# A change to a kernel

A Trainium2 kernel in raw Bass. Each change is traced through the code before it is run; then its result is given, and at the end why.

## The inputs

From the reference program:

~~~python
D_MODEL = 1024
BATCH = 1
SEQ = 512
DEPTH = 1
CHUNK = 64
D_SSM = D_MODEL // 2
SSM_GROUP = 16
N_GROUPS = D_SSM // SSM_GROUP
STATE = 64
N_HEADS = 8
HEAD_DIM = 64
D_ATTN = N_HEADS * HEAD_DIM
D_IN = D_SSM + 3 * D_ATTN
D_FF = 4 * D_MODEL
Q_BLOCK = 128
EPS = 1e-6
DT_MIN = 1e-3
DT_MAX = 1e-1
DEPTH_2 = 2
PLE_DIM = 256
N_MIXERS = 2
GLA_HEADS = 4
GLA_KEY_DIM = D_MODEL // 2
GLA_VAL_DIM = D_MODEL
GLA_DK = GLA_KEY_DIM // GLA_HEADS
GLA_DV = GLA_VAL_DIM // GLA_HEADS
GLA_GATE_RANK = 16
GLA_GATE_NORMALIZER = 16.0
GLA_CHUNK = 64
GLA_IN = 2 * GLA_KEY_DIM + 2 * GLA_VAL_DIM + GLA_GATE_RANK
FOX_HEADS = 16
FOX_WIDTH = D_MODEL
FOX_HD = FOX_WIDTH // FOX_HEADS
FOX_BLOCK = 128
FOX_IN = 4 * FOX_WIDTH + FOX_HEADS
N_GLA = (DEPTH_2 + 1) // 2
N_FOX = DEPTH_2 // 2
_drawn_inputs = setup_inputs
def setup_inputs(seed=0):
    out = dict(first_inputs(seed))
    for name, value in second_inputs(seed + 1).items():
        if name != "x":
            out[name + "_2"] = value
    return out
def setup_inputs(seed=0):
    import zlib
    import numpy as np
    out = dict(_drawn_inputs(seed))
    spreads = {}
    factors = {'norm_mix': 4.43,
     'A_re': 200.0,
     'A_im': 2.676,
     'log_dt': 2.805,
     'B_re': 3.722,
     'B_im': 3.753,
     'C_re': 3.796,
     'C_im': 3.806,
     'b_glu': 8.0,
     'b_gate': 8.0,
     'norm_mlp': 2.819,
     'norm_mixer_2': 2.876,
     'gla_o_norm_2': 5.788,
     'fox_q_norm_2': 8.0,
     'fox_k_norm_2': 8.0,
     'ple_norm_2': 200.0,
     'final_norm_2': 20.519}
    for name, (base, spread) in spreads.items():
        noise = np.random.default_rng([zlib.crc32(name.encode()), seed]).standard_normal(out[name].shape)
        drawn = base * np.exp(spread * noise) if base else spread * noise
        out[name] = __import__('jax').numpy.asarray(drawn.astype(out[name].dtype))
    for name, factor in factors.items():
        out[name] = (out[name] * factor).astype(out[name].dtype)
    return out
~~~

## The kernel

This version passes the check below. Parts that the changes do not touch are left out, as marked.

~~~python
from contextlib import ExitStack
import concourse.bass as bass
import concourse.mybir as mybir
import numpy as np
F32 = mybir.dt.float32
F32R = mybir.dt.float32r
U32 = mybir.dt.uint32
ALU = mybir.AluOpType
ACT = mybir.ActivationFunctionType
AX = mybir.AxisListType
P = 128
T = 512
D = 1024
DC = D // P
TT = T // P
DH = 512
HC = DH // P
# ... lines 18 to 26 left out
TWO_PI = float(np.nextafter(np.float32(2 * np.pi), np.float32(0)))
# ... lines 28 to 38 left out
U_F = U_PLE0 + 5
U_FOX = U_F + 1
# ... lines 41 to 45 left out
DONE = [0]
# ... lines 47 to 65 left out
KB_AT = {0: 0, 1: 512, 3: 896, 2: 1024}
QB_AT = {3: 0, 2: 512, 0: 896, 1: 1024}
# ... lines 68 to 71 left out
    def do(self, ins):
        ins.then_inc(self.sem, 1)
        self.n += 1
    def sync(self):
        self.eng.wait_ge(self.sem, self.base + self.n)
# ... lines 77 to 82 left out
def build(nc, wstream, xT, pT, vecs_d, cst_d, s5p_d, cpad_d, wa2_d, outT):
    ctx = ExitStack()
    with ctx:
# ... lines 86 to 90 left out
        uhi = sb("uhi", [P, DC, T], F32R)
        ulo = sb("ulo", [P, DC, T], F32R)
# ... lines 93 to 96 left out
        ident = sb("ident", [P, P])
# ... lines 98 to 108 left out
        eps_b, one_b, halfpi_b, zero_b = (biases[:, k:k + 1] for k in range(4))
# ... lines 110 to 115 left out
        with scope() as m:
            ys = sb("ys", [P, HC, T], F32, m)
            ya = sb("ya", [P, HC, T], F32, m)
            with scope() as e:
# ... lines 120 to 126 left out
                vT = sb("vT", [P, T], F32, e)
# ... lines 128 to 144 left out
                    s5b = sb("s5b", [P, 6, 512], F32, s)
                with scope() as s:
                    vhi = sb("vhi", [P, TT, P], F32R, s)
                    vlo = sb("vlo", [P, TT, P], F32R, s)
# ... lines 149 to 151 left out
                    cosT = sb("cosT", [P, 4, T], F32, s)
                    sinT = sb("sinT", [P, 4, T], F32, s)
# ... lines 154 to 174 left out
        with scope() as m:
# ... lines 176 to 202 left out
            with scope() as s:
                fl = sb("fl", [16, 3, T], F32, s)
                nchi = sb("nchi", [16, T], F32R, s)
                nclo = sb("nclo", [16, T], F32R, s)
                cmhi = sb("cmhi", [16, T], F32R, s)
                cmlo = sb("cmlo", [16, T], F32R, s)
                gq8 = sb("gq8", [P, 1], F32, s)
                qk = sb("qk", [P, 2, T], F32, s)
# ... lines 211 to 216 left out
                fvT = sb("fvT", [P, T], F32, s)
                fvhi = sb("fvhi", [P, TT, P], F32R, s)
                fvlo = sb("fvlo", [P, TT, P], F32R, s)
# ... lines 220 to 225 left out
        ps = ctx.enter_context(nc.psum_tensor("ps", [P, 8, 512], F32))
# ... lines 227 to 238 left out
        block_done = sem("block_done")
# ... lines 240 to 247 left out
        B_ready, BT_done = sem("s5_B_scaled"), sem("s5_B_transposed")
        bs_ready, nim_ready = sem("s5_B_staged"), sem("s5_C_ready")
        q_hi, qk_ready, vT_ready, uch_ready = sem("qk_hi"), sem("qk_ready"), sem("vT_ready"), sem("u_ssm_ready")
        v_tr, v_hi, v_ready = sem("v_transposed"), sem("v_hi"), sem("v_ready")
        phase_ready, table_ready = sem("s5_phase"), sem("s5_tables")
        bu_done, bu_used, z5_done, rot_out, y5_done, ys_done = (sem("s5_" + n) for n in (
# ... lines 254 to 256 left out
        w_hi, w_ready, pv_done, ya_done = sem("att_w_hi"), sem("att_w_ready"), sem("att_out"), sem("att_stored")
# ... lines 258 to 271 left out
        qk_copy, qk_sq, qk_ss, fy_done, qk_n, fq_hi, fq_ready = (sem("fox_" + n) for n in (
            "qk", "squares", "sums", "guess", "qk_normed", "qk_hi", "qk_ready"))
        fvT_ready, g_copy, fv_tr, fv_hi, fv_ready = (sem("fox_" + n) for n in ("vT", "g", "v_transposed", "v_hi", "v_ready"))
        cm_ready, fz_done, max_done, exp_done, p_done, pt_done, pt_hi, pt_ready, fpv_done, fo_done = (
# ... lines 276 to 309 left out
        def _(pool):
# ... lines 311 to 317 left out
            def mixer(i, last=False):
                for p in range(4):
# ... lines 320 to 325 left out
                    nc.gpsimd.tensor_tensor(rout2[:, :, :], zst[:, :, :],
                                            sinT[:, p, :].unsqueeze(1).to_broadcast([P, 2, T]),
                                            ALU.mult).then_inc(rot_out, 1)
# ... lines 329 to 348 left out
        def _(pe):
            def three(out, lh, ll, rh, rl_, start, stop=False, done=None):
                nc.tensor.matmul(out, lh, rh, start=start, stop=False, skip_group_check=True)
                nc.tensor.matmul(out, lh, rl_, start=False, stop=False, skip_group_check=True)
                mm = nc.tensor.matmul(out, ll, rh, start=False, stop=stop, skip_group_check=True)
                if done is not None:
                    mm.then_inc(done, 1)
            def gemm(n, slot, blocks, cols, hi, lo, by_k=False, k_wait=None):
                pe.wait_ge(lo_done, n + 1)
                wh = whi[:, slot, :].rearrange("p (k c) -> p k c", c=cols)
                wl = wlo[:, slot, :].rearrange("p (k c) -> p k c", c=cols)
                def step(b, k):
                    col, w0, kc, x0, bank = b
                    three(ps[:, bank, :], wh[:, w0 + k, col:col + P], wl[:, w0 + k, col:col + P],
                          hi[:, x0 + k, :], lo[:, x0 + k, :], k == 0, k == kc - 1,
                          block_done if k == kc - 1 else None)
                if by_k:
                    for k in range(blocks[0][2]):
                        if k_wait is not None:
                            k_wait(k)
                        for b in blocks:
                            step(b, k)
                else:
                    for b in blocks:
                        for k in range(b[2]):
# ... lines 374 to 379 stand in the diff
                for c in range(DC):
                    pe.wait_ge(sq_done, 8 * j + c + 1)
                    nc.tensor.matmul(ps[:, SS_BANK[j], :], ones[:, :], sq[:, c % 2, :], start=(c == 0),
                                     stop=(c == DC - 1)).then_inc(ss_done, 1)
            def s5_prepare():
                pe.wait_ge(B_ready, 2)
                pe.wait_ge(cst_sem, 16 * N_CST)
                for r in range(2):
                    for c in range(HC):
                        mm = nc.tensor.transpose(ps[:, 5 + r, c * P:(c + 1) * P], s5b[:, 2 + r, c * P:(c + 1) * P],
                                                 ident[:, :])
# ... lines 391 to 396 stand in the diff
                        pe.wait_ge(bu_used, i * 4 + p)
                    pe.wait_ge(bs_ready, i + 1)
                    pe.wait_ge(uch_ready, i + 1)
# ... lines 400 to 402 left out
                                     stop=True).then_inc(bu_done, 1)
# ... lines 404 to 410 stand in the diff
                    for kb in range(TT):
                        out = zf[:, KB_AT[kb]:KB_AT[kb] + T - kb * P]
                        keys = slice(kb * P, (kb + 1) * P)
                        three(out, qkhi[rows, 1, keys], qklo[rows, 1, keys], qkhi[rows, 0, kb * P:],
                              qklo[rows, 0, kb * P:], kb != 3)
                        mm = nc.tensor.matmul(out[:, 0:P], identr[:, :], keymaskr[:, :], start=False, stop=False,
                                              skip_group_check=True)
                    mm.then_inc(z_done, 1)
                def log_weights(hh):
                    pe.wait_ge(l_ready, i * 2 + (hh + 1))
                    for kb in range(TT):
                        for kc in range(kb, TT):
# ... lines 423 to 425 left out
                            for part in (athi, atlo):
                                mm = nc.tensor.matmul(zf[:, at:at + n], lhs[:, :], part[:, KB_AT[kc]:KB_AT[kc] + n],
                                                      start=False, stop=False, skip_group_check=True)
                    mm.then_inc(tri_done, 1)
                def weigh_values(hh):
                    pe.wait_ge(w_ready, i * 2 + (hh + 1))
                    for kb in range(TT):
                        n = T - kb * P
                        three(ps[:, Z0, kb * P:], vhi[:, kb, :], vlo[:, kb, :], athi[:, KB_AT[kb]:KB_AT[kb] + n],
                              atlo[:, KB_AT[kb]:KB_AT[kb] + n], kb == 0, kb == TT - 1,
                              pv_done if kb == TT - 1 else None)
                def y(p):
                    pe.wait_ge(rot_out, i * 4 + (p + 1))
                    pe.wait_ge(nim_ready, i + 1)
                    pairs = [(Cs[:, p, 0, :], rout1[:, 0, :]), (Cs[:, p, 0, :], rout2[:, 1, :]),
                             (Cs[:, p, 1, :], rout2[:, 0, :]), (Cn[:, p, :], rout1[:, 1, :])]
# ... lines 442 to 474 stand in the diff
                pe.wait_ge(sig_evac, 2)
                gemm(n + 2, (n + 2) % 2, two(0), 256, uhi, ulo)
                pe.wait_ge(sig_evac, 4)
                gemm(n + 3, (n + 3) % 2, two(2), 256, uhi, ulo)
                pe.wait_ge(ys_done, HC)
                pe.wait_ge(y_ready, HC)
                gemm(n + 4, (n + 4) % 2, [(m * P, 0, HC, 0, 4 + m) for m in range(4)], 512, yhi, ylo)
# ... lines 482 to 485 left out
                def gemm_up(k, blocks, bank):
# ... lines 487 to 489 left out
                    for m in range(2):
                        for b, (xh, xl) in enumerate(((yhi, ylo), (ahi, alo))):
                            for kk in range(HC):
                                w = b * HC + kk
                                three(ps[:, bank + 2 * m + b, :], wh[:, w, m * P:(m + 1) * P], wl[:, w, m * P:(m + 1) * P],
                                      xh[:, kk, :], xl[:, kk, :], kk == 0, kk == HC - 1,
                                      block_done if kk == HC - 1 else None)
# ... lines 497 to 514 left out
                gemm(n, n % 2, two(4), 256, mhi, mlo, True, lambda k: pe.wait_ge(mg_ready, k + 1))
# ... lines 516 to 520 left out
            def ff(i):
                for q in range(2):
# ... lines 523 to 527 left out
                    first = u_wait(1)
# ... lines 529 to 541 left out
            def gla_head(i, last=False):
# ... lines 543 to 554 left out
                for t in range(TT):
                    mm = nc.tensor.transpose(ps[:, 4, t * P:(t + 1) * P], kdec[:, t * P:(t + 1) * P], ident[:, :])
# ... lines 557 to 585 left out
                for dv in range(2):
                    pe.wait_ge(gsq_done, i * 2 + (dv + 1))
                    mm = nc.tensor.matmul(ps[:, 4, :], ones[:, :], gsq[:, dv, :], start=(dv == 0), stop=(dv == 1))
                mm.then_inc(gss_mm, 1)
            def residual_gemm(n, added, k_wait):
                for b in range(4):
                    if b >= 2:
                        pe.wait_ge(h_added, added + 2 * (b - 1))
                    gemm(n + b, (n + b) % 2, two(2 * (b % 2)), 256, uhi, ulo, b == 0, k_wait if b == 0 else None)
            def gate_gemm(n):
                for b in range(4):
                    if b >= 2:
                        pe.wait_ge(g_evac, 2 * (b - 1))
                    gemm(n + b, (n + b) % 2, two(2 * (b % 2)), 256, uhi, ulo)
            def ple_proj(layer, n):
# ... lines 601 to 604 left out
                for m in range(DC):
                    if m >= 3:
                        pe.wait_ge(pp_done, 8 * layer + m - 2)
                    for k in range(2):
                        three(ps[:, 4 + m % 3, :], wh[:, k, m * P:(m + 1) * P], wl[:, k, m * P:(m + 1) * P], pehi[:, k, :],
                              pelo[:, k, :], k == 0, k == 1, block_done if k == 1 else None)
            def ple_gate(layer, n, j):
                for b in range(4):
                    if b >= 2:
                        pe.wait_ge(sg_done, 8 * layer + 2 * (b - 1))
                    gemm(n + b, (n + b) % 2, two(2 * (b % 2)), 256, uhi, ulo, b == 0, u_wait(j) if b == 0 else None)
            TB = 5
            tf = flat[:, TB * 512:TB * 512 + NZ]
            def fox_qk_sums(i):
                pe.wait_ge(qk_sq, i + 1)
# ... lines 620 to 625 stand in the diff
                        pe.wait_ge(fq_ready, i + 1)
                    pe.wait_ge(cm_ready, i * 2 + (hh + 1))
                    rows = slice(64 * hh, 64 * hh + 64)
                    for qb in range(TT - 1, -1, -1):
                        n = (qb + 1) * P
                        out = zf[:, QB_AT[qb]:QB_AT[qb] + n]
                        toks = slice(qb * P, (qb + 1) * P)
                        three(out, fqhi[rows, 0, toks], fqlo[rows, 0, toks], fqhi[rows, 1, 0:n], fqlo[rows, 1, 0:n],
                              qb != 0)
                        for part in (cmhi, cmlo):
                            nc.tensor.matmul(out, onesr[0:16, :], part[:, 0:n], start=False, stop=False,
                                             skip_group_check=True)
                        mm = nc.tensor.matmul(out[:, n - P:n], identr[:, :], querymaskr[:, :], start=False, stop=False,
                                              skip_group_check=True)
                    mm.then_inc(fz_done, 1)
                def transpose_probs(hh):
                    pe.wait_ge(p_done, i * 2 + (hh + 1))
                    if hh == 0:
                        pe.wait_ge(fv_ready, i + 1)
                    else:
                        pe.wait_ge(fo_done, i * 2 + 1)
                    for qb in range(TT):
                        for kb in range(qb + 1):
                            at = KB_AT[kb] + (qb - kb) * P
                            mm = nc.tensor.transpose(tf[:, at:at + P], pr[:, QB_AT[qb] + kb * P:QB_AT[qb] + (kb + 1) * P],
                                                     ident[:, :])
                    mm.then_inc(pt_done, 1)
                def weigh_values(hh):
                    pe.wait_ge(pt_ready, i * 2 + (hh + 1))
                    for kb in range(TT):
                        n = T - kb * P
# ... lines 657 to 686 stand in the diff
            mixer(HC - 1, True)
# ... lines 688 to 694 left out
            gemm(U_GLA, U_GLA % 2, two(0), 256, uhi, ulo)
# ... lines 696 to 704 left out
            gemm(U_F, U_F % 2, [(0, 0, DC, 0, 0)], 256, uhi, ulo, True, u_wait(5))
            pe.wait_ge(f_evac, 1)
            gemm(U_FOX, U_FOX % 2, two(0), 256, uhi, ulo)
# ... lines 708 to 713 stand in the diff
            residual_gemm(U_FOXO, 88, lambda k: pe.wait_ge(gated, 8 + k + 1))
# ... lines 715 to 719 left out
        def _(act):
            own = Chain(act, act_own)
            A = nc.scalar.activation
            def copy(out, in_, scale=1.0):
                return A(out, in_, ACT.Copy, scale=scale)
            def split_hi(n, slot, parity_turn, done_before=None):
                act.wait_ge(landed[slot], parity_turn * 16 + 16)
                if done_before is not None:
                    act.wait_ge(block_done, done_before)
                copy(whi[:, slot, :], wraw[:, slot, :]).then_inc(hi_done, 1)
            def split_static(n):
                if n < NU:
                    split_hi(n, n % 2, n // 2, DONE[n - 1] if n >= 2 else None)
            def rsqrt_guess(out, tmp, sums, mean, ln_done, done, turn):
                A(tmp, sums, ACT.Ln, bias=eps_b, scale=mean).then_inc(ln_done, 1)
                act.wait_ge(ln_done, turn)
                A(out, tmp, ACT.Exp, scale=-0.5).then_inc(done, 1)
            def norm(j, h_wait, keep=False):
                for c in range(DC):
# ... lines 739 to 741 left out
                    A(sq[:, c % 2, :], h[:, c, :], ACT.Square).then_inc(sq_done, 1)
                act.wait_ge(ss_done, 8 * j + 8)
                rsqrt_guess(rs_y[:, :], rs_ln[:, :], ps[:, SS_BANK[j], :], 1.0 / D, ln_done, y_done, j + 1)
                if not keep:
                    u = NORM_U[j]
                    for c in range(DC):
                        act.wait_ge(un_done, 8 * u + c + 1)
                        copy(uhi[:, c, :], un[:, c % 2, :]).then_inc(u_hi, 1)
            def s5_prepare():
                act.wait_ge(par_in, 32)
                A(s5p[:, 3, :], s5p[:, 2, :], ACT.Exp).then_inc(s5_exp, 1)
                act.wait_ge(s5_arg, 1)
                A(s5p[:, 6, :], s5p[:, 4, :], ACT.Exp).then_inc(s5_exp, 1)
                act.wait_ge(s5_arg, 2)
                A(s5p[:, 14, :], s5p[:, 12, :], ACT.Sin, scale=TWO_PI).then_inc(s5_trig, 1)
                own.do(A(s5p[:, 13, :], s5p[:, 12, :], ACT.Abs))
                own.sync()
                A(s5p[:, 15, :], s5p[:, 13, :], ACT.Sin, scale=-TWO_PI, bias=halfpi_b).then_inc(s5_trig, 1)
            def s5_stage():
                act.wait_ge(BT_done, 1)
                own.do(copy(BT[:, :, 0, :], ps[:, 5, :].rearrange("p (c n) -> p c n", c=HC)))
                own.do(copy(BT[:, :, 1, :], ps[:, 6, :].rearrange("p (c n) -> p c n", c=HC)))
                own.sync()
                copy(Bs[:, :, :], BT[:, 0, :, :]).then_inc(bs_ready, 1)
            Z0 = 2
            zf = flat[:, Z0 * 512:Z0 * 512 + NZ]
            def evac_qk(i):
# ... lines 769 to 790 stand in the diff
                    own.sync()
                    own.do(A(att[:, :], att[:, :], ACT.Exp, scale=-1.0))
                    own.sync()
                    A(att[:, :], att[:, :], ACT.Ln, bias=one_b).then_inc(l_done, 1)
                def weights(hh):
                    act.wait_ge(sp_done, i * 2 + (hh + 1))
                    copy(athi[:, :], att[:, :]).then_inc(l_hi, 1)
                    act.wait_ge(tri_done, i * 2 + (hh + 1))
# ... lines 799 to 819 stand in the diff
                    act.wait_ge(ys_done, c + 1)
                    own.do(A(ys[:, c, :], ys[:, c, :], ACT.Gelu_apprx_tanh))
                own.sync()
                for c in range(HC):
                    copy(yhi[:, c, :], ys[:, c, :]).then_inc(ye_hi, 1)
                act.wait_ge(ya_done, 2 * HC)
                for c in range(HC):
                    copy(ahi[:, c, :], ya[:, c, :]).then_inc(ye_hi, 1)
                def gates(unit, branch, m):
                    for b in range(2):
                        act.wait_ge(block_done, DONE[unit] + b + 1)
                        A(gate[:, branch, m % 4 + b, :], ps[:, 2 * branch + b, :], ACT.Sigmoid,
                          bias=vec("b_gate", DC * branch + m + b)).then_inc(sig_evac, 1)
# ... lines 833 to 835 left out
                for m in range(4):
                    act.wait_ge(block_done, DONE[n + 4] + m + 1)
                    if m >= 2:
                        act.wait_ge(y2_done, m - 1)
                    A(glu[:, m % 2, :], ps[:, 4 + m, :], ACT.Sigmoid, bias=vec("b_glu", m)).then_inc(sig_evac, 1)
                split_static(n + 6)
                for m in range(HC):
                    act.wait_ge(y2_done, m + 1)
                    copy(yhi[:, m, :], ys[:, m, :]).then_inc(ye_hi, 1)
                def sums_hi(unit, m0):
                    for m in range(m0, m0 + 2):
                        act.wait_ge(mg_done, m + 1)
                        copy(mhi[:, m, :], mg[:, m % 2, :]).then_inc(mg_hi, 1)
# ... lines 849 to 926 left out
            def gate_evac(n):
                for b in range(4):
                    for k in range(2):
                        act.wait_ge(block_done, DONE[n + b] + k + 1)
                        copy(gr[:, 2 * b + k, :], ps[:, 2 * (b % 2) + k, :]).then_inc(g_evac, 1)
                    split_static(n + b + 2)
            def gated_out(turn):
                act.wait_ge(g_evac, 8) if turn == 0 else act.wait_ge(g_copy, FOX_PAIRS)
                for c in range(DC):
                    A(gr[:, c, :], gr[:, c, :], ACT.Silu).then_inc(silu_done, 1)
                for c in range(DC):
                    act.wait_ge(prod_done, 8 * turn + c + 1)
                    copy(uhi[:, c, :], og[:, c, :]).then_inc(gated_hi, 1)
# ... lines 940 to 942 left out
            def ple_split(layer):
                act.wait_ge(pe_sem, 16 * layer + 16)
                for k in range(2):
                    copy(pehi[:, k, :], pe_in[:, k, :]).then_inc(pe_hi, 1)
            def ple_evac(layer, n):
                for m in range(DC):
                    act.wait_ge(block_done, DONE[n] + m + 1)
                    copy(pp[:, m, :], ps[:, 4 + m % 3, :]).then_inc(pp_done, 1)
                split_static(n + 2)
            def ple_gate(layer, n):
                for b in range(4):
                    for k in range(2):
                        m = 2 * b + k
                        act.wait_ge(block_done, DONE[n + b] + k + 1)
                        if m >= 2:
                            act.wait_ge(h_added, 80 + 16 * layer + m - 1)
                        A(sg[:, m % 2, :], ps[:, 2 * (b % 2) + k, :], ACT.Sigmoid).then_inc(sg_done, 1)
                    split_static(n + b + 2)
            tf = flat[:, 5 * 512:5 * 512 + NZ]
            def fox_prepare():
                act.wait_ge(block_done, DONE[U_F + 1])
                own.do(A(fl[:, 0, :], ps[0:16, 0, :], ACT.Identity, bias=vecs[0:16, VEC["fox_b_f"]:VEC["fox_b_f"] + 1]))
                own.sync()
                A(fl[:, 1, :], fl[:, 0, :], ACT.Abs).then_inc(f_evac, 1)
                act.wait_ge(f_evac, 1)
                own.do(A(fl[:, 1, :], fl[:, 1, :], ACT.Exp, scale=-1.0))
                own.sync()
# ... lines 970 to 993 stand in the diff
                        n = (qb + 1) * P
                        e = A(pr[:, QB_AT[qb]:QB_AT[qb] + n], zf[:, QB_AT[qb]:QB_AT[qb] + n], ACT.Exp,
                              bias=nmax[:, qb:qb + 1], accum_out=rsum[:, qb:qb + 1])
# ... lines 997 to 1000 left out
                def probs_hi(hh):
                    act.wait_ge(pt_done, i * 2 + (hh + 1))
                    copy(pthi[:, :], tf).then_inc(pt_hi, 1)
                def store(hh):
                    act.wait_ge(fpv_done, i * 2 + (hh + 1))
                    rows = slice(64 * hh, 64 * hh + 64)
# ... lines 1007 to 1023 stand in the diff
            act.wait_ge(x_in, 16)
# ... lines 1025 to 1027 left out
            split_static(0)
            split_static(1)
# ... lines 1030 to 1038 stand in the diff
                own.leave(HC - 1)
            mixer(HC - 1, True)
# ... lines 1041 to 1048 left out
            act.wait_ge(block_done, DONE[U_GLA + 1])
# ... lines 1050 to 1061 left out
            norm(4, h_from_adds(72))
            ple_gate(0, U_PLE0 + 1)
# ... lines 1064 to 1073 stand in the diff
                fox(i)
                own.leave(FOX_PAIRS - 1)
# ... lines 1076 to 1085 left out
        def _(dve):
            own = Chain(dve, dve_own)
            V = nc.vector
            def split_lo(n, slot):
                dve.wait_ge(hi_done, n + 1)
                V.tensor_tensor(wlo[:, slot, :], wraw[:, slot, :], whi[:, slot, :], ALU.subtract).then_inc(lo_done, 1)
            def split_static(n):
                if n < NU:
                    split_lo(n, n % 2)
# ... lines 1095 to 1106 left out
            def norm(j, gain):
                norm_scale(j)
                u = NORM_U[j]
                def lo(c):
                    dve.wait_ge(u_hi, 8 * u + c + 1)
                    V.tensor_tensor(ulo[:, c, :], un[:, c % 2, :], uhi[:, c, :], ALU.subtract).then_inc(u_ready, 1)
# ... lines 1113 to 1131 left out
            def s5_prepare():
# ... lines 1133 to 1151 left out
                TTp(r[12], r[18], r[19], ALU.subtract).then_inc(s5_arg, 1)
# ... lines 1153 to 1169 left out
                own.do(TTp(r[22], r[22], r[23], ALU.subtract))
# ... lines 1171 to 1183 left out
                TTp(b(2), b(2), b(4), ALU.subtract).then_inc(B_ready, 1)
                TTp(b(3), b(3), b(5), ALU.add).then_inc(B_ready, 1)
# ... lines 1186 to 1192 stand in the diff
                step(V.tensor_tensor(a, a, b, ALU.subtract))
                step(V.scalar_tensor_tensor(a, tvec[:, :], lo_s, a, ALU.mult, ALU.add))
                step(V.tensor_scalar(b, a, ROUND, ROUND, ALU.add, ALU.subtract))
                V.tensor_tensor(cosT[:, p, :], a, b, ALU.subtract).then_inc(phase_ready, 1)
            Z0, S0 = 2, 5
            zf = flat[:, Z0 * 512:Z0 * 512 + NZ]
            def evac_qk(i):
                dve.wait_ge(q_hi, i * 2 + 1)
                V.scalar_tensor_tensor(qklo[:, 0, :], ps[:, 0, :], 0.125, qkhi[:, 0, :], ALU.mult,
# ... lines 1202 to 1221 stand in the diff
                def softplus(hh):
                    dve.wait_ge(l_done, i * 2 + (hh + 1))
                    V.scalar_tensor_tensor(att[:, :], zf, 0.0, att[:, :], ALU.max, ALU.add).then_inc(sp_done, 1)
                def fail_lo(hh):
                    dve.wait_ge(l_hi, i * 2 + (hh + 1))
                    V.tensor_tensor(atlo[:, :], att[:, :], athi[:, :], ALU.subtract).then_inc(l_ready, 1)
# ... lines 1228 to 1251 stand in the diff
                if not last:
                    split_lo(i * 2 + 5, 1)
            def merge():
                n = U_MERGE
                for c in range(2 * HC):
                    dve.wait_ge(ye_hi, c + 1)
                    dst, src, hi = ((ylo, ys, yhi), (alo, ya, ahi))[c // HC]
                    V.tensor_tensor(dst[:, c % HC, :], src[:, c % HC, :], hi[:, c % HC, :], ALU.subtract).then_inc(y_ready, 1)
# ... lines 1260 to 1265 left out
                for m in range(HC):
                    dve.wait_ge(ye_hi, 2 * HC + m + 1)
                    V.tensor_tensor(ylo[:, m, :], ys[:, m, :], yhi[:, m, :], ALU.subtract).then_inc(y_ready, 1)
                def up(unit, m0, bank):
                    for m in range(m0, m0 + 2):
                        b = bank + 2 * (m - m0)
                        for br in range(2):
                            dve.wait_ge(block_done, DONE[unit] + 2 * (m - m0) + br + 1)
# ... lines 1274 to 1280 left out
                        if m > m0:
                            for mm in (m - 1, m):
                                dve.wait_ge(mg_hi, mm + 1)
                                V.tensor_tensor(mlo[:, mm, :], mg[:, mm % 2, :], mhi[:, mm, :],
                                                ALU.subtract).then_inc(mg_ready, 1)
# ... lines 1286 to 1398 left out
            def gated_out(turn):
# ... lines 1400 to 1402 left out
                for c in range(DC):
                    dve.wait_ge(gated_hi, 8 * turn + c + 1)
                    V.tensor_tensor(ulo[:, c, :], og[:, c, :], uhi[:, c, :], ALU.subtract).then_inc(gated, 1)
            def ple_split(layer):
                for k in range(2):
                    dve.wait_ge(pe_hi, 2 * layer + k + 1)
                    V.tensor_tensor(pelo[:, k, :], pe_in[:, k, :], pehi[:, k, :], ALU.subtract).then_inc(pe_ready, 1)
# ... lines 1410 to 1419 left out
            def fox_prepare():
# ... lines 1421 to 1424 left out
                step(V.tensor_tensor(fl[:, 0, :], fl[:, 1, :], fl[:, 2, :], ALU.subtract))
# ... lines 1426 to 1428 left out
                step(V.tensor_tensor(nclo[:, :], fl[:, 2, :], nchi[:, :], ALU.subtract))
            def fox_qk_norm(i):
                dve.wait_ge(fln_done, i + 1)
                own.do(V.tensor_scalar(f_half[:, :, :], ps[:, Z0:Z0 + 2, :], 0.5 / 64, 0.5 * EPS, ALU.mult, ALU.add))
                dve.wait_ge(fy_done, i + 1)
                newton(f_y[:, :, :], f_half[:, :, :], f_ln[:, :, :], f_y[:, :, :])
# ... lines 1435 to 1447 stand in the diff
                        n = (qb + 1) * P
# ... lines 1449 to 1462 left out
                            own.do(r)
# ... lines 1464 to 1484 stand in the diff
                V.tensor_copy(dst[:, :], cst_in[:, k, :]).then_inc(consts_ready, 1)
            V.tensor_copy(identr[:, :], ident[:, :]).then_inc(consts_ready, 1)
            dve.wait_ge(bias_ready, 1)
            norm(0, "norm_mix")
            split_static(0)
            split_static(1)
# ... lines 1491 to 1497 stand in the diff
                own.leave(HC - 1)
# ... lines 1499 to 1523 left out
            norm(5, "norm_mixer1")
# ... lines 1525 to 1531 stand in the diff
                fox(i)
# ... lines 1533 to 1574 left out
    for hh in range(GLA_H):
# ... lines 1576 to 1659 left out
~~~

## The check

Each version is built for the chip and then run in the instruction-level simulator with its race detector on. The run must end, and the outputs must be finite and agree with the reference within bounds. A version can fail by a data race, a semaphore race, a deadlock, NaN or inf, wrong values, a read of memory that it has not written, or a refusal by the build. The simulator fills memory that was never written with NaN and refuses most reads of bytes that still belong to an earlier tile. The race detector takes semaphore waits and drains, with what follows from them, as order. Queue order serves between TensorE's matmuls and transposes, except in the row-tile case below; on another engine it does not order a compute instruction's write after an earlier compute instruction's read, whatever the distance. It also counts as data races, when nothing orders them, two engines on one PSUM bank and 32-partition quadrant, reads included; two matmuls from different row tiles of one tiling mode into one bank and quadrant; and two Pool instructions in which different Q7 cores both read or both write the same 16 partitions, the cores being counted from each operand's start partition. A wait on an engine's compute instruction covers its earlier compute instructions. Most reads of SBUF or PSUM bytes last written under another tensor's name are refused, padding included.

## Change 1, to the kernel above

~~~diff
--- before.py
+++ after.py
@@ -374,6 +374,8 @@
                             step(b, k)
             def two(bank):
                 return [(0, 0, DC, 0, bank), (P, 0, DC, 0, bank + 1)]
+            def one(k):
+                return [(k * P, 0, DC, 0, k)]
             def u_wait(j):
                 return lambda k: pe.wait_ge(u_ready, 8 * NORM_U[j] + k + 1)
             def norm_sums(j):
@@ -391,6 +393,11 @@
                 mm.then_inc(BT_done, 1)
             Z0, Z1, Z2, S0, YB = 2, 3, 4, 5, 7
             zf = flat[:, Z0 * 512:Z0 * 512 + NZ]
+            def transpose_values(i):
+                pe.wait_ge(vT_ready, i + 1)
+                for t in range(TT):
+                    mm = nc.tensor.transpose(ps[:, 0, t * P:(t + 1) * P], vT[:, t * P:(t + 1) * P], ident[:, :])
+                mm.then_inc(v_tr, 1)
             def mixer(i, last=False):
                 def bu(p):
                     if p >= 1:
@@ -404,7 +411,6 @@
                 def scores(hh):
                     if hh == 0:
                         pe.wait_ge(qk_ready, i * 2 + 2)
-                        pe.wait_ge(v_ready, i + 1)
                     else:
                         pe.wait_ge(ya_done, i * 2 + 1)
                     rows = slice(64 * hh, 64 * hh + 64)
@@ -442,33 +448,35 @@
                     for k, (c, r) in enumerate(pairs):
                         mm = nc.tensor.matmul(ps[:, YB, :], c, r, start=(p == 0 and k == 0), stop=(p == 3 and k == 3))
                     mm.then_inc(y5_done, 1)
-                pe.wait_ge(vT_ready, i + 1)
-                for t in range(TT):
-                    mm = nc.tensor.transpose(ps[:, Z0, t * P:(t + 1) * P], vT[:, t * P:(t + 1) * P], ident[:, :])
-                mm.then_inc(v_tr, 1)
+                scores(0)
                 bu(0)
-                scores(0)
+                pe.wait_ge(v_ready, i + 1)
+                if not last:
+                    gemm(i * 2 + 2, 0, one(0), 256, uhi, ulo)
                 bu(1)
                 y(0)
                 log_weights(0)
+                if not last:
+                    gemm(i * 2 + 2, 0, one(1), 256, uhi, ulo)
+                weigh_values(0)
                 bu(2)
+                scores(1)
                 y(1)
-                weigh_values(0)
-                scores(1)
-                if not last:
-                    gemm(i * 2 + 2, 0, two(0), 256, uhi, ulo)
+                if not last:
+                    pe.wait_ge(qk_ready, i * 2 + 3)
+                    gemm(i * 2 + 3, 1, one(0), 256, uhi, ulo)
                 bu(3)
                 y(2)
                 log_weights(1)
+                if not last:
+                    pe.wait_ge(qk_ready, i * 2 + 4)
+                    gemm(i * 2 + 3, 1, one(1), 256, uhi, ulo)
+                    transpose_values(i + 1)
+                weigh_values(1)
                 y(3)
-                weigh_values(1)
-                if not last:
-                    pe.wait_ge(qk_ready, i * 2 + 4)
-                    gemm(i * 2 + 3, 1, two(0), 256, uhi, ulo)
+                pe.wait_ge(ya_done, i * 2 + 2)
             def merge():
                 n = U_MERGE
-                pe.wait_ge(vT_ready, HC)
-                pe.wait_ge(uch_ready, HC)
                 gemm(n, n % 2, two(0), 256, uhi, ulo)
                 pe.wait_ge(ya_done, 2 * HC)
                 gemm(n + 1, (n + 1) % 2, two(2), 256, uhi, ulo)
@@ -620,6 +628,11 @@
                 for k in range(2):
                     mm = nc.tensor.matmul(ps[:, Z0 + k, :], headones[:, :], qksq[:, k, :], start=True, stop=True)
                 mm.then_inc(qk_ss, 1)
+            def fox_transpose_values(i):
+                pe.wait_ge(fvT_ready, i + 1)
+                for t in range(TT):
+                    mm = nc.tensor.transpose(ps[:, TB + 2, t * P:(t + 1) * P], fvT[:, t * P:(t + 1) * P], ident[:, :])
+                mm.then_inc(fv_tr, 1)
             def fox(i, last=False):
                 def scores(hh):
                     if hh == 0:
@@ -657,30 +670,31 @@
                         three(ps[:, TB, kb * P:], fvhi[:, kb, :], fvlo[:, kb, :], pthi[:, KB_AT[kb]:KB_AT[kb] + n],
                               ptlo[:, KB_AT[kb]:KB_AT[kb] + n], kb == 0, kb == TT - 1,
                               fpv_done if kb == TT - 1 else None)
-                pe.wait_ge(fvT_ready, i + 1)
-                for t in range(TT):
-                    mm = nc.tensor.transpose(ps[:, TB + 2, t * P:(t + 1) * P], fvT[:, t * P:(t + 1) * P], ident[:, :])
-                mm.then_inc(fv_tr, 1)
                 scores(0)
                 if not last:
-                    pe.wait_ge(g_copy, i + 1)
-                    gemm(i * 2 + (U_FOX + 2), U_FOX % 2, two(0), 256, uhi, ulo)
+                    gemm(i * 2 + (U_FOX + 2), U_FOX % 2, one(0), 256, uhi, ulo)
                 transpose_probs(0)
                 scores(1)
+                if not last:
+                    pe.wait_ge(g_copy, i + 1)
+                    gemm(i * 2 + (U_FOX + 2), U_FOX % 2, one(1), 256, uhi, ulo)
                 weigh_values(0)
                 transpose_probs(1)
                 if not last:
                     fox_qk_sums(i + 1)
+                    pe.wait_ge(qk_copy, i * 2 + 4)
+                    gemm(i * 2 + (U_FOX + 3), (U_FOX + 1) % 2, one(0), 256, uhi, ulo)
                 weigh_values(1)
                 if not last:
-                    pe.wait_ge(qk_copy, i * 2 + 4)
-                    gemm(i * 2 + (U_FOX + 3), (U_FOX + 1) % 2, two(0), 256, uhi, ulo)
+                    fox_transpose_values(i + 1)
+                    gemm(i * 2 + (U_FOX + 3), (U_FOX + 1) % 2, one(1), 256, uhi, ulo)
             pe.wait_ge(cst_sem, 16 * N_CST)
             norm_sums(0)
             gemm(0, 0, two(0), 256, uhi, ulo, True, u_wait(0))
             pe.wait_ge(qk_ready, 2)
             gemm(1, 1, two(0), 256, uhi, ulo)
             s5_prepare()
+            transpose_values(0)
             pe.wait_ge(consts_ready, 6)
             with nc.tensor.Fori(0, HC - 1) as i:
                 mixer(i)
@@ -708,6 +722,7 @@
             fox_qk_sums(0)
             pe.wait_ge(qk_copy, 2)
             gemm(U_FOX + 1, (U_FOX + 1) % 2, two(0), 256, uhi, ulo)
+            fox_transpose_values(0)
             with nc.tensor.Fori(0, FOX_PAIRS - 1) as i:
                 fox(i)
             fox(FOX_PAIRS - 1, True)
@@ -769,22 +784,23 @@
                 act.wait_ge(block_done, i * 4 + 2)
                 copy(qkhi[:, 0, :], ps[:, 0, :], 0.125).then_inc(q_hi, 1)
                 copy(qkhi[:, 1, :], ps[:, 1, :]).then_inc(q_hi, 1)
-            def evac_vu(i, first=False):
+            def evac_v(i):
+                act.wait_ge(block_done, i * 4 + 3)
+                copy(vT[:, :], ps[:, 0, :]).then_inc(vT_ready, 1)
+            def values_hi(i):
+                act.wait_ge(v_tr, i + 1)
+                copy(vhi[:, :, :], ps[:, 0, :].rearrange("p (t c) -> p t c", t=TT)).then_inc(v_hi, 1)
+            def evac_u(i):
                 act.wait_ge(block_done, i * 4 + 4)
-                copy(vT[:, :], ps[:, 0, :]).then_inc(vT_ready, 1)
-                if not first:
-                    act.wait_ge(ys_done, i)
                 copy(uch[:, :], ps[:, 1, :]).then_inc(uch_ready, 1)
+            def table(i, p):
+                act.wait_ge(phase_ready, i * 4 + (p + 1))
+                own.do(A(sinT[:, p, :], cosT[:, p, :], ACT.Sin, scale=-TWO_PI))
+                own.sync()
+                own.do(A(cosT[:, p, :], cosT[:, p, :], ACT.Abs))
+                own.sync()
+                A(cosT[:, p, :], cosT[:, p, :], ACT.Sin, scale=-TWO_PI, bias=halfpi_b).then_inc(table_ready, 1)
             def mixer(i, last=False):
-                act.wait_ge(v_tr, i + 1)
-                copy(vhi[:, :, :], ps[:, Z0, :].rearrange("p (t c) -> p t c", t=TT)).then_inc(v_hi, 1)
-                for p in range(4):
-                    act.wait_ge(phase_ready, i * 4 + (p + 1))
-                    own.do(A(sinT[:, p, :], cosT[:, p, :], ACT.Sin, scale=-TWO_PI))
-                    own.sync()
-                    own.do(A(cosT[:, p, :], cosT[:, p, :], ACT.Abs))
-                    own.sync()
-                    A(cosT[:, p, :], cosT[:, p, :], ACT.Sin, scale=-TWO_PI, bias=halfpi_b).then_inc(table_ready, 1)
                 def log1p(hh):
                     act.wait_ge(z_done, i * 2 + (hh + 1))
                     own.do(A(att[:, :], zf, ACT.Abs))
@@ -799,21 +815,32 @@
                     own.do(A(att[:, :], zf, ACT.Exp))
                     own.sync()
                     copy(athi[:, :], att[:, :]).then_inc(w_hi, 1)
+                def store(hh):
                     act.wait_ge(pv_done, i * 2 + (hh + 1))
                     rows = slice(64 * hh, 64 * hh + 64)
                     copy(ya[rows, i, :], ps[rows, Z0, :]).then_inc(ya_done, 1)
                 log1p(0)
                 weights(0)
+                table(i, 2)
+                table(i, 3)
+                store(0)
                 log1p(1)
                 if not last:
                     evac_qk(i + 1)
                     split_hi(None, 0, i + 2, i * 4 + 6)
                 weights(1)
                 if not last:
-                    evac_vu(i + 1)
-                    split_hi(None, 1, i + 2, i * 4 + 8)
+                    evac_v(i + 1)
+                    table(i + 1, 0)
+                store(1)
+                if not last:
+                    values_hi(i + 1)
+                    table(i + 1, 1)
+                    act.wait_ge(ys_done, i + 1)
+                    evac_u(i + 1)
                     act.wait_ge(bu_done, i * 4 + 4)
                     copy(Bs[:, :, :], BT[:, i + 1, :, :]).then_inc(bs_ready, 1)
+                    split_hi(None, 1, i + 2, i * 4 + 8)
             def merge():
                 n = U_MERGE
                 for c in range(HC):
@@ -970,24 +997,28 @@
                 A(fl[:, 1, :], fl[:, 1, :], ACT.Ln, bias=biases[0:16, 1:2]).then_inc(f_ln_done, 1)
                 act.wait_ge(c_ready, 1)
                 copy(nchi[:, :], fl[:, 2, :]).then_inc(f_exp, 1)
-            def fox_qk_evac(i):
-                act.wait_ge(block_done, i * 4 + (DONE[U_FOX] + 2))
-                copy(qk[:, 0, :], ps[:, 0, :]).then_inc(qk_copy, 1)
-                copy(qk[:, 1, :], ps[:, 1, :]).then_inc(qk_copy, 1)
+            def fox_evac(i, k):
+                act.wait_ge(block_done, i * 4 + (DONE[U_FOX] + 1 + k))
+                copy(qk[:, k, :], ps[:, k, :]).then_inc(qk_copy, 1)
+            def fox_squares(i):
                 act.wait_ge(qk_copy, i * 2 + 2)
                 A(qksq[:, :, :], qk[:, :, :], ACT.Square).then_inc(qk_sq, 1)
             def fox_qk_norm(i):
                 act.wait_ge(qk_ss, i + 1)
                 rsqrt_guess(f_y[:, :, :], f_ln[:, :, :], ps[:, Z0:Z0 + 2, :], 1.0 / 64, fln_done, fy_done, i + 1)
+            def fox_qk_hi(i):
                 act.wait_ge(qk_n, i + 1)
                 copy(fqhi[:, :, :], qk[:, :, :]).then_inc(fq_hi, 1)
-            def fox_vg_evac(i):
+            def fox_v_evac(i):
+                act.wait_ge(block_done, i * 4 + (DONE[U_FOX] + 3))
+                copy(fvT[:, :], ps[:, 0, :]).then_inc(fvT_ready, 1)
+            def fox_values_hi(i):
+                act.wait_ge(fv_tr, i + 1)
+                copy(fvhi[:, :, :], ps[:, 7, :].rearrange("p (t c) -> p t c", t=TT)).then_inc(fv_hi, 1)
+            def fox_g_evac(i):
                 act.wait_ge(block_done, i * 4 + (DONE[U_FOX] + 4))
-                copy(fvT[:, :], ps[:, 0, :]).then_inc(fvT_ready, 1)
                 copy(gr[:, i, :], ps[:, 1, :]).then_inc(g_copy, 1)
             def fox(i, last=False):
-                act.wait_ge(fv_tr, i + 1)
-                copy(fvhi[:, :, :], ps[:, 7, :].rearrange("p (t c) -> p t c", t=TT)).then_inc(fv_hi, 1)
                 def exps(hh):
                     act.wait_ge(max_done, i * 2 + (hh + 1))
                     for qb in range(TT):
@@ -1007,17 +1038,23 @@
                     copy(og[rows, i, :], ps[rows, 5, :]).then_inc(fo_done, 1)
                 exps(0)
                 if not last:
-                    fox_qk_evac(i + 1)
-                    split_hi(None, U_FOX % 2, i + (U_FOX + 4) // 2, i * 4 + (DONE[U_FOX] + 6))
+                    fox_evac(i + 1, 0)
                 probs_hi(0)
                 exps(1)
+                if not last:
+                    fox_evac(i + 1, 1)
+                    fox_squares(i + 1)
                 store(0)
                 probs_hi(1)
                 if not last:
                     fox_qk_norm(i + 1)
+                    split_hi(None, U_FOX % 2, i + (U_FOX + 4) // 2, i * 4 + (DONE[U_FOX] + 6))
+                    fox_v_evac(i + 1)
                 store(1)
                 if not last:
-                    fox_vg_evac(i + 1)
+                    fox_qk_hi(i + 1)
+                    fox_values_hi(i + 1)
+                    fox_g_evac(i + 1)
                     split_hi(None, (U_FOX + 1) % 2, i + (U_FOX + 5) // 2, i * 4 + (DONE[U_FOX] + 8))
             def h_from_adds(base):
                 return lambda eng, c: eng.wait_ge(h_added, base + c + 1)
@@ -1030,9 +1067,13 @@
             s5_prepare()
             evac_qk(0)
             split_static(2)
-            evac_vu(0, True)
+            evac_v(0)
+            evac_u(0)
             split_static(3)
             s5_stage()
+            values_hi(0)
+            table(0, 0)
+            table(0, 1)
             with nc.scalar.Fori(0, HC - 1) as i:
                 own.enter(i, 14)
                 mixer(i)
@@ -1064,10 +1105,15 @@
             norm(5, h_from_adds(80))
             fox_prepare()
             split_static(U_F + 2)
-            fox_qk_evac(0)
+            fox_evac(0, 0)
+            fox_evac(0, 1)
+            fox_squares(0)
             split_static(U_FOX + 2)
             fox_qk_norm(0)
-            fox_vg_evac(0)
+            fox_qk_hi(0)
+            fox_v_evac(0)
+            fox_values_hi(0)
+            fox_g_evac(0)
             split_static(U_FOX + 3)
             with nc.scalar.Fori(0, FOX_PAIRS - 1) as i:
                 own.enter(i, 6)
@@ -1186,7 +1232,7 @@
             def phase(i, p):
                 hi_s, lo_s = s5p[:, 7, bass.ds(i * 4 + p, 1)], s5p[:, 8, bass.ds(i * 4 + p, 1)]
                 a, b = ph[:, 0, :], ph[:, 1, :]
-                if p >= 1:
+                if not (isinstance(i, int) and i == 0 and p == 0):
                     dve.wait_ge(phase_ready, i * 4 + p)
                 step(V.tensor_scalar(a, tvec[:, :], hi_s, None, ALU.mult))
                 step(V.tensor_scalar(b, a, ROUND, ROUND, ALU.add, ALU.subtract))
@@ -1202,20 +1248,24 @@
                                        ALU.subtract).then_inc(qk_ready, 1)
                 dve.wait_ge(q_hi, i * 2 + 2)
                 V.tensor_tensor(qklo[:, 1, :], ps[:, 1, :], qkhi[:, 1, :], ALU.subtract).then_inc(qk_ready, 1)
+            def values_lo(i):
+                dve.wait_ge(v_hi, i + 1)
+                V.tensor_tensor(vlo[:, :, :], ps[:, 0, :].rearrange("p (t c) -> p t c", t=TT), vhi[:, :, :],
+                                ALU.subtract).then_inc(v_ready, 1)
             def mixer(i, last=False):
                 def pair(p):
                     cos2 = cosT[:, p, :].unsqueeze(1).to_broadcast([P, 2, T])
                     sin2 = sinT[:, p, :].unsqueeze(1).to_broadcast([P, 2, T])
                     dve.wait_ge(bu_done, i * 4 + (p + 1))
                     dve.wait_ge(table_ready, i * 4 + (p + 1))
-                    if p >= 1:
-                        dve.wait_ge(rot_out, i * 4 + p)
                     own.do(V.tensor_tensor(rin[:, :, :], ps[:, S0:S0 + 2, :], cos2, ALU.mult))
                     V.tensor_tensor(rin2[:, :, :], ps[:, S0:S0 + 2, :], sin2, ALU.mult).then_inc(bu_used, 1)
                     dve.wait_ge(bu_used, i * 4 + (p + 1))
                     own.do(V.tensor_tensor(rin[:, 0, :], rin[:, 0, :], rin2[:, 1, :], ALU.subtract))
                     own.do(V.tensor_tensor(rin[:, 1, :], rin[:, 1, :], rin2[:, 0, :], ALU.add))
                     own.sync()
+                    if p >= 1:
+                        dve.wait_ge(rot_out, i * 4 + p)
                     decay = s5p[:, 6, bass.ds(i * 4 + p, 1)].to_broadcast([P, T])
                     own.do(V.tensor_tensor_scan(zst[:, 0, :], decay, rin[:, 0, :], 0.0, ALU.mult, ALU.add))
                     V.tensor_tensor_scan(zst[:, 1, :], decay, rin[:, 1, :], 0.0, ALU.mult, ALU.add).then_inc(z5_done, 1)
@@ -1228,24 +1278,27 @@
                 def w_lo(hh):
                     dve.wait_ge(w_hi, i * 2 + (hh + 1))
                     V.tensor_tensor(atlo[:, :], att[:, :], athi[:, :], ALU.subtract).then_inc(w_ready, 1)
-                dve.wait_ge(v_hi, i + 1)
-                V.tensor_tensor(vlo[:, :, :], ps[:, Z0, :].rearrange("p (t c) -> p t c", t=TT), vhi[:, :, :],
-                                ALU.subtract).then_inc(v_ready, 1)
-                for p in range(4):
-                    phase(i, p)
                 pair(0)
                 softplus(0)
                 fail_lo(0)
                 pair(1)
+                phase(i, 3)
                 w_lo(0)
                 pair(2)
+                if not last:
+                    phase(i + 1, 0)
+                    phase(i + 1, 1)
                 softplus(1)
                 if not last:
                     evac_qk(i + 1)
                     split_lo(i * 2 + 4, 0)
                 fail_lo(1)
                 pair(3)
+                if not last:
+                    phase(i + 1, 2)
                 w_lo(1)
+                if not last:
+                    values_lo(i + 1)
                 dve.wait_ge(y5_done, i * 4 + 4)
                 V.scalar_tensor_tensor(ys[:, i, :], uch[:, :], vecs[:, bass.ds(i + VEC["D_skip"], 1)],
                                        ps[:, 7, :], ALU.mult, ALU.add).then_inc(ys_done, 1)
@@ -1435,13 +1488,18 @@
                 own.do(V.scalar_tensor_tensor(qk[:, 0, :], qk[:, 0, :], gq8[:, :], f_y[:, 0, :], ALU.mult, ALU.mult))
                 V.scalar_tensor_tensor(qk[:, 1, :], qk[:, 1, :], vec("fox_k_norm"), f_y[:, 1, :], ALU.mult,
                                        ALU.mult).then_inc(qk_n, 1)
+            def fox_qk_lo(i):
                 dve.wait_ge(fq_hi, i + 1)
                 V.tensor_tensor(fqlo[:, :, :], qk[:, :, :], fqhi[:, :, :], ALU.subtract).then_inc(fq_ready, 1)
+            def fox_bias(i, hh):
+                row = ident[0:16, bass.ds(i * 2 + hh, 1)]
+                own.do(V.tensor_scalar(cmhi[:, :], nchi[:, :], row, None, ALU.mult))
+                V.tensor_scalar(cmlo[:, :], nclo[:, :], row, None, ALU.mult).then_inc(cm_ready, 1)
+            def fox_values_lo(i):
+                dve.wait_ge(fv_hi, i + 1)
+                V.tensor_tensor(fvlo[:, :, :], ps[:, 7, :].rearrange("p (t c) -> p t c", t=TT), fvhi[:, :, :],
+                                ALU.subtract).then_inc(fv_ready, 1)
             def fox(i, last=False):
-                def bias(hh):
-                    row = ident[0:16, bass.ds(i * 2 + hh, 1)]
-                    own.do(V.tensor_scalar(cmhi[:, :], nchi[:, :], row, None, ALU.mult))
-                    V.tensor_scalar(cmlo[:, :], nclo[:, :], row, None, ALU.mult).then_inc(cm_ready, 1)
                 def row_max(hh):
                     dve.wait_ge(fz_done, i * 2 + (hh + 1))
                     for qb in range(TT):
@@ -1464,21 +1522,19 @@
                 def probs_lo(hh):
                     dve.wait_ge(pt_hi, i * 2 + (hh + 1))
                     V.tensor_tensor(ptlo[:, :], tf, pthi[:, :], ALU.subtract).then_inc(pt_ready, 1)
-                bias(0)
-                dve.wait_ge(fv_hi, i + 1)
-                V.tensor_tensor(fvlo[:, :, :], ps[:, 7, :].rearrange("p (t c) -> p t c", t=TT), fvhi[:, :, :],
-                                ALU.subtract).then_inc(fv_ready, 1)
                 row_max(0)
-                bias(1)
+                fox_bias(i, 1)
                 normalise(0)
-                if not last:
-                    split_lo(i * 2 + (U_FOX + 4), U_FOX % 2)
                 probs_lo(0)
                 row_max(1)
                 normalise(1)
                 probs_lo(1)
                 if not last:
+                    fox_bias(i + 1, 0)
                     fox_qk_norm(i + 1)
+                    split_lo(i * 2 + (U_FOX + 4), U_FOX % 2)
+                    fox_qk_lo(i + 1)
+                    fox_values_lo(i + 1)
                     split_lo(i * 2 + (U_FOX + 5), (U_FOX + 1) % 2)
             dve.wait_ge(cst_sem, 16 * N_CST)
             for k, dst in enumerate((onesr, keymaskr, querymaskr, trir, negonesr)):
@@ -1491,7 +1547,11 @@
             s5_prepare()
             evac_qk(0)
             split_static(2)
+            dve.wait_ge(BT_done, 1)
+            for p in range(3):
+                phase(0, p)
             split_static(3)
+            values_lo(0)
             with nc.vector.Fori(0, HC - 1) as i:
                 own.enter(i, 36)
                 mixer(i)
@@ -1525,7 +1585,10 @@
             fox_prepare()
             split_static(U_F + 2)
             split_static(U_FOX + 2)
+            fox_bias(0, 0)
             fox_qk_norm(0)
+            fox_qk_lo(0)
+            fox_values_lo(0)
             split_static(U_FOX + 3)
             with nc.vector.Fori(0, FOX_PAIRS - 1) as i:
                 own.enter(i, 21)
~~~

### Trace

**Step 1. Hunks in order.**
- PE `one(k)`: one block, weight columns k*P, bank k.
- PE `transpose_values(i)`: vT into bank 0 (was Z0 = bank 2), `v_tr`.
- `scores(0)`: loses the `v_ready` wait, which moves behind `bu(0)`.
- PE mixer: new order, gemms 2i+2 and 2i+3 split by bank, closing wait on `ya_done`; merge loses two waits.
- PE fox: `fox_transpose_values` (bank 7) moved to the previous trip, gemms split.
- PE prologues call both transpose helpers.
- ACT: `evac_v`, `values_hi`, `evac_u`, `table`, `store` separated and reordered; fox evacuations likewise.
- DVE: `phase` guard, `values_lo`, `pair` with a later `rot_out` wait, phases one trip ahead; `fox_bias`, `fox_qk_lo`, `fox_values_lo` moved.

**Step 2. Prologue.** Does `transpose_values(0)` collide in bank 0? Gemm 1 writes V there, `evac_v(0)` waits `block_done` 3 and raises `vT_ready`, and the transposes wait for 1. ACT reaches `values_hi(0)` after `s5_stage`, whose `BT_done` wait also covers the PE reads of s5b, should vhi or cosT share its bytes. DVE places `dve.wait_ge(BT_done, 1)` ahead of its phases. `phase(0,0)` writes ph before reading it. `values_lo(0)` needs `v_hi` 1, from ACT before its tables. No cycle here.

**Step 3. Banks 0 and 1, trip i = 0.** `one(0)` of unit 2 writes bank 0; its readers were `values_hi(0)` and `values_lo(0)`. `pe.wait_ge(v_ready, i + 1)` stands before it. `one(1)` writes bank 1, read by `evac_u(0)`; `bu` waits `uch_ready` 1. Counts go to `block_done` 6, and `evac_qk(1)` waits 1*4+2 = 6. Unit 3 `one(0)` waits `qk_ready` 3, raised after both engines finished q in bank 0. Unit 3 `one(1)` waits 4. `evac_v(1)` wants 7, `evac_u(1)` wants 8, as produced. `transpose_values(1)` waits `vT_ready` 2. At i = 2 the same figures are 14, 15, 16, and units 8 and 9 are split for merge.

**Step 4. Merge without its waits.** Banks 0 and 1 are overwritten by unit 8. In `mixer(3, True)` PE has waited `v_ready` 4 and, in `bu`, `uch_ready` 4. These imply the removed waits. Banks 2 and 3 are covered by `ya_done` 8.

**Step 5. zf and V.** Could `scores(0)` of trip i+1 overwrite bank 2 before `store(1)`? The new closing `pe.wait_ge(ya_done, i * 2 + 2)` prevents it. `weigh_values(0)` waits `w_ready`, behind the exp that reads zf; `scores(1)` waits `ya_done` 2i+1. Does `values_hi(i+1)` overwrite vhi under `weigh_values(1)`? It follows `store(1)`, which waits `pv_done` 2i+2, and vlo follows through `v_hi`. vT is rewritten after `v_tr` i+1 was seen in the previous trip. `evac_qk(i+1)` follows `z_done` 2i+2, the last read of qkhi.

**Step 6. rin and rin2, the moved wait.** Queue order on DVE does not order a write after a read. The first write of rin in `pair(1)` comes after the scans of `pair(0)`, which read it. Between them `fail_lo(0)` waits `l_hi`; ACT raised that after `sp_done`, an instruction behind the scans. So the scans are covered. Between `pair(1)` and `pair(2)` lie the synced steps of `phase(i, 3)`. Between `pair(2)` and `pair(3)` lie two phases, or in the last mixer `softplus(1)` and `fail_lo(1)`, with the same `l_hi` chain. From `pair(3)` to the next trip, `phase(i+1, 2)` syncs. rin2's readers are in `own.sync()`. zst still has `rot_out` before the scans for p >= 1, and for p = 0 `y5_done` 4i+4 implies `rot_out` 4i+4.

**Step 7. cosT and sinT ahead of time.** `phase(i+1, 0)` and `phase(i+1, 1)` overwrite slots 0 and 1 after `pair(2)`, which waited `rot_out` 4i+2, so Pool finished pairs 0 and 1. `phase(i+1, 2)` follows `rot_out` 4i+3. `phase(i, 3)` follows `pair(1)`, with `rot_out` 4i+1 > 4i. DVE's own reads are behind `bu_used` and `own.sync`. ACT writes sinT after `phase_ready`, so it inherits this. The ph buffer: `phase(i+1, 0)` waits `phase_ready` 4i+4, the end of `phase(i, 3)`. Pool's first reads are left out. Before `mixer(3)`, `phase_ready` stands at 15, what `table(3, 2)` wants.

**Step 8. Own counts.** DVE mixer: pairs 4×4 = 16, phases 4×5 = 20, total 36. ACT: tables 4×2, log1p 2×2, weights 2×1, total 14. Fox DVE keeps two biases and one norm per trip, so 21 is undisturbed; fox ACT's moved pieces contain no `own.do`.

**Step 9. Deadlock in the mixer.** ACT `table(i, 3)` needs `phase(i, 3)`, needing `pair(1)`, needing `bu(1)` and table 1 from earlier. `w_lo(0)` follows, then `weigh_values(0)`, `store(0)`, `scores(1)`, `y(1)`. `pair(3)` needs `rot_out` 4i+3; if Pool waits for y(1) before reusing rout, that is already issued. PE's `qk_ready` 2i+3 needs softplus(1), hence `scores(1)`, earlier on PE. `transpose_values(i+1)` needs `evac_v`, before `store(1)` on ACT. DVE `values_lo(i+1)` needs `values_hi`, which precedes ACT's `ys_done` wait, while ys follows on DVE. The order runs without a ring.

**Step 10. YB and uch.** `y(0)` of trip i+1 starts bank 7 afresh. It waits `rot_out`, behind `z5_done` on DVE, behind ys. uch is rewritten after `ys_done` i+1, which covers PE's bu(3) through `y5_done`.

**Step 11. Fox banks.** `one(0)` writes bank 0: `fvT_ready` i+1 was taken by the earlier transpose. `one(1)` waits `g_copy` i+1. The next unit's blocks wait `qk_copy` 2i+4. `fox_transpose_values(i+1)` fills bank 7 after `weigh_values(1)`, whose `pt_ready` 2i+2 means tf was read by both engines. `transpose_probs(0)` next trip waits `fv_ready`, which descends from ACT after `store(1)`, so bank 5 is free too. fvhi is rewritten after `fpv_done` 2i+2. Block counts 5, 6, 7, 8 past `DONE[U_FOX]` match the four waits.

**Step 12. Fox buffers and cycle.** `fox_evac(i+1, 0)` overwrites qk[0] after `max_done`, which is behind `fox_qk_lo(i)` on DVE. cmhi: `fox_bias(i+1, 0)` follows `row_max(1)`, which waited `fz_done` 2i+2. f_y and f_ln: ACT has seen `qk_n` i+1. fqhi follows `store(1)`. DVE `fox_qk_lo` waits `fq_hi`, needing `store(1)`, needing `probs_lo(1)`, earlier on DVE. `fox_evac(i+1, 1)` needs PE past `scores(1)`, whose `cm_ready` comes from `fox_bias(i, 1)`. Both directions run out.

**Step 13. Legality.** All moved operands keep their engines; transposes are fp32 into one bank, and `bass.ds` takes (i+1)-based indices that stay in range. No space is added.

**Step 14. Weighing.** No fault stands. The riskiest access is the rewrite of rin in `pair(p)` without `rot_out`; it is closed by `dve.wait_ge(l_hi, i * 2 + (hh + 1))` for pair 1 and for pair 3 of the last mixer, and by the synced phases for the others. Residual doubt sits in Pool's omitted lines and in unseen aliasing. The forecast is a pass.

Verdict before the run: it passes the check (chance of passing: 84 in 100).

### Result

The version passed the check.

## Why change 1 passed

A near version failed with a data race:

~~~text
RaceCondition: Single-core race (core 0)
WRITE(cosT) without proper synchronization with prior op READ(s5b) which is PE instruction #105, but this WRITE is only synchronized with PE instructions through #56.
Prior Instruction I-328 :  PE Matmult wait:S[consts_in]>=208 out=[dt.float32@ps_set+2560:[[4096, 128], [1, 128]]] in=[dt.float32@ident_set:[[128, 128], [1, 128]], dt.float32@s5b_set+1024:[[3072, 128], [1, 128]]] start_tensor_calc=True stop_tensor_calc=True is_transpose=True tile_size=(128, 128) tile_position=(0, 0) 
[cut]
~~~

From that version to this one:

~~~diff
--- before.py
+++ after.py
@@ -1547,7 +1547,8 @@
             s5_prepare()
             evac_qk(0)
+            split_static(2)
+            dve.wait_ge(BT_done, 1)
             for p in range(3):
                 phase(0, p)
-            split_static(2)
             split_static(3)
             values_lo(0)
~~~

The easiest place to break is the start, where `phase(0, p)` now runs before the loop. `s5b` belongs to one `with scope() as s:`; the next holds `vhi`, `vlo`, `cosT` and `sinT`, so `cosT` can take `s5b`'s bytes while PE still transposes them.

In the kernel before the change, all phases stood in `mixer` behind `dve.wait_ge(v_hi, i + 1)`. That descends from `v_tr`, raised by PE after the `s5b` transposes. The change drops that path for phases 0 to 2; `dve.wait_ge(BT_done, 1)` replaces it, since `BT_done` is raised on the last transpose.

The near version lacked that wait, and its message names exactly this pair: `WRITE(cosT)` against `READ(s5b)`, PE #105, ordered only through #56. The numbers fit: 8 norm-sum matmuls and 48 of gemm 0 make 56, reached through `block_done` 2; gemm 1 adds 48, so #105 is the first transpose. `split_static(2)` moved too, but the ACT split behind it waits only for an earlier gemm's blocks, so likely it orders nothing more (not run alone).

The deciding rule, that a wait on an engine's compute instruction covers its earlier compute instructions and that only semaphore waits and drains, with what follows from them, order two engines, comes from the check's text. The Trainium skill's overview agrees that engines need a semaphore between them.

The trace in hindsight. The forecast was right. Step 2 decided it: it tied `BT_done` to "the PE reads of s5b, should vhi or cosT share its bytes" and placed the DVE wait ahead of the phases. It left the overlap conditional, and step 14 ranked the rin rewrite as riskiest instead; the near run shows the overlap is real. Steps 7 and 9 rested on left-out Pool lines, step 9 with "if Pool waits for y(1)"; step 6 took `step` as synced, its definition being left out. The pass settles these doubts for the simulator and its race detector, not for the chip.

To carry over. When writes are hoisted from a loop into a prologue, check whether the target reuses bytes of a closed scope, and whether a wait on that engine covers the last read of the old tensor by every other engine.
